# A change to a kernel

A Trainium2 kernel in Tile. Each change is traced through the code before it is run; then its result is given, and at the end why.

## The inputs

From the reference program:

~~~python
D_MODEL = 1024
BATCH = 1
SEQ = 1024
DEPTH = 1
DEC_BATCH = 8
DEC_SEQ = 1
PAST_LEN = 8192
PAGE_SIZE = 128
N_HEADS = 8
HEAD_DIM_K = 128
HEAD_DIM_V = 128
QK_DIM = N_HEADS * HEAD_DIM_K
V_DIM = N_HEADS * HEAD_DIM_V
QKV_DIM = 2 * QK_DIM + V_DIM
SHORT_CONV = 4
CHUNK = 64
CONF_DIM = D_MODEL // 2
CONF_CONV = 31
D_FF = 2816
FFN_CONV = 3
IN_COLS = QKV_DIM + V_DIM + 2 * N_HEADS + 2 * CONF_DIM + 2 * D_MODEL
NORM_EPS = 1e-6
kernel_name = "hybrid_gated_deltanet_conformer_convffn_step"
_first_inputs = setup_inputs
_narrow_inputs = setup_inputs
~~~

The reference program's inputs, by name, type and shape:

~~~text
x_prompt: float32 [1, 1024, 1024]
x_sample: float32 [8, 1, 1024]
state_delta: float32 [1, 8, 8, 128, 128]
state_qkv_conv: float32 [1, 8, 3, 3072]
state_conf_conv: float32 [1, 8, 30, 512]
state_ffn_conv: float32 [1, 8, 2, 5632]
norm_mix_w: float32 [1, 1024]
w_in: float32 [1, 1024, 7184]
conv_qkv_w: float32 [1, 4, 3072]
a_log: float32 [1, 8]
dt_bias: float32 [1, 8]
delta_norm_w: float32 [1, 128]
w_o_delta: float32 [1, 1024, 1024]
conf_conv_w: float32 [1, 31, 512]
conf_conv_b: float32 [1, 512]
conf_ln_w: float32 [1, 512]
conf_ln_b: float32 [1, 512]
w_o_conf: float32 [1, 512, 1024]
w_out: float32 [1, 1024, 1024]
norm_ffn_w: float32 [1, 1024]
w_up: float32 [1, 1024, 5632]
ffn_conv_w: float32 [1, 3, 5632]
ffn_conv_b: float32 [1, 5632]
w_down: float32 [1, 2816, 1024]
norm_final_w: float32 [1024]
~~~

## The kernel

This version passes the check below. Parts that the changes do not touch are left out, as marked.

~~~python
from contextlib import ExitStack
import numpy as np
import concourse.bass as bass
import concourse.tile as tile
from concourse import mybir
F32 = mybir.dt.float32
F32R = mybir.dt.float32r
I32 = mybir.dt.int32
AF = mybir.ActivationFunctionType
ALU = mybir.AluOpType
PSUM = bass.MemoryType.PSUM
DRAM = bass.MemoryType.DRAM
P = 128
D = 1024
KT = D // P
T = 1024
NB = 8
NT = T + NB
TH = 344
NTH = 3
NH = 8
NC = T // P
HB = 32
CONF = 512
CI = CONF // P
CW = 31
SC = 4
FF = 2816
NF = FF // P
FW = 3
EPS = 1e-6
MAGIC = 1597463007.0
QS = float(P) ** -0.5
C_ID = 0
C_ONE = 128
# ... lines 36 to 44 left out
IN_SHAPES = dict(
    xT=(KT, P, NT), wq=(NH, P, KT, P), wk=(NH, P, KT, P), wv=(NH, P, KT, P), wz=(NH, P, KT, P),
    wba=(P, KT, P), wa=(CI, P, KT, P), wb=(CI, P, KT, P), wga=(KT, P, KT, P), wgb=(KT, P, KT, P),
    wod=(KT, P, KT, P), woc=(KT, P, CI, P), wout=(KT, P, KT, P), wup=(2 * NF, P, KT, P), wdn=(NF, P, KT, P),
    const=(P, C_ALL), cqw=(P, NH, 3, SC), ccw=(P, CI, CW), ccv=(P, 3, CI), cfw=(P, 2 * NF, FW), cfb=(P, 2 * NF),
    nrm=(P, 3, KT), dnw=(P, 1), bab=(16, 1), alog=(1, NH),
    sqkv=(NH, P, 3, NB, SC), sconf=(CI, P, NB, CW), sffn=(P, 2 * NF, NB, FW), sdel=(NH, P, NB, P),
)
OUT_SHAPES = dict(
    y=(KT, P, NT), dp=(P, NH, P), qp=(P, 24, SC - 1), cp=(P, CI, CW - 1), fp=(P, 2 * NF, FW - 1),
    ds=(NH, P, NB, P), qs=(NH, P, 3, NB, SC), cs=(CI, P, NB, CW), fs=(P, 2 * NF, NB, FW),
)
def body(tc, I, O):
    nc = tc.nc
    top = ExitStack()
    R = dict(reuse_waits="tile")
    def mul(out, a, b):
        nc.vector.tensor_tensor(out=out, in0=a, in1=b, op=ALU.mult)
    def add(out, a, b):
        nc.vector.tensor_tensor(out=out, in0=a, in1=b, op=ALU.add)
    def sub(out, a, b):
        nc.vector.tensor_tensor(out=out, in0=a, in1=b, op=ALU.subtract)
    def stt(out, a, s, b, op0, op1):
        nc.vector.scalar_tensor_tensor(out=out, in0=a, scalar=s, in1=b, op0=op0, op1=op1)
    def split(hi, lo, x):
# ... lines 70 to 75 stand in the diff
        ap = top.enter_context(tc.tile_pool(name="act", bufs=1, side="left", **R))
        mmp = top.enter_context(tc.tile_pool(name="mmp", bufs=3, space=PSUM, **R))
        const = cp.tile([P, C_N], F32, name="const")
        nc.sync.dma_start(const, I["const"][:, 0:C_N])
        ident = const[:, C_ID:C_ID + P]
        ones = const[:, C_ONE:C_ONE + P]
# ... lines 82 to 86 left out
        nc.sync.dma_start(nrm, I["nrm"])
        th = [(t * TH, TH, TH if t < 2 else T - 2 * TH) for t in range(NTH)]
        def rsqrt(out, x, pool, shape, iters=3):
            t = pool.tile(shape, F32, tag="rs_t", name="rs_t")
            nc.vector.tensor_scalar(out=out.bitcast(I32), in0=x.bitcast(I32), scalar1=-0.5, scalar2=MAGIC,
                                    op0=ALU.mult, op1=ALU.add)
            for _ in range(iters):
                mul(t, out, out)
                stt(t, t, -0.5, x, ALU.mult, ALU.mult)
# ... lines 96 to 109 stand in the diff
        wstate = dict(i=0, ready=[], n=len(wlist))
        def load_w(src, pool, htag="whi", ltag="wlo", bufs=3):
            kt = src.shape[1]
            raw = wp.tile([P, kt, P], F32, tag="wraw", name="wraw")
            nc.sync.dma_start(raw, src)
# ... lines 115 to 121 stand in the diff
                wstate["ready"].append(load_w(wlist[wstate["i"]], wp))
                wstate["i"] += 1
            w = wstate["ready"].pop(0)
            if wstate["i"] < wstate["n"]:
# ... lines 126 to 145 stand in the diff
            x = pool.tile([P, nj], F32, tag="nrm_x", name="nrm_x")
            nc.vector.memset(x, 1.0)
# ... lines 148 to 162 stand in the diff
            for t, (t0, n, _) in enumerate(th):
                xt = xp.tile([P, KT, TH], F32, tag="xt", name="xt")
                acc = xp.tile([P, TH], F32, tag="acc", name="acc")
                for k in range(KT):
                    nc.sync.dma_start(xt[:, k, :], I["xT"][k, :, t0:t0 + n])
                    if k == 0:
                        nc.scalar.activation(acc, xt[:, k, :], AF.Square)
                    else:
                        sq = xp.tile([P, TH], F32, tag="sq", name="sq")
                        nc.scalar.activation(sq, xt[:, k, :], AF.Square)
                        add(acc, acc, sq)
                rb = col_rsqrt(xp, lambda: psn.tile([P, 3], F32, tag="nrm_c", name="nrm_c"),
                               lambda: psn.tile([P, TH], F32, tag="nrm_b", name="nrm_b"), acc, TH, 1.0 / D)
                for k in range(KT):
                    stt(xt[:, k, :], xt[:, k, :], nrm[:, 0, k:k + 1], rb, ALU.mult, ALU.mult)
                    split(hhi[t][:, k, :], hlo[t][:, k, :], xt[:, k, :])
        cqw = cp.tile([P, NH, 3, SC], F32, name="cqw")
        ccw = cp.tile([P, CI, CW], F32, name="ccw")
# ... lines 181 to 184 left out
        for tl, nm in ((cqw, "cqw"), (ccw, "ccw"), (ccv, "ccv"), (dnw, "dnw"), (bab, "bab")):
            nc.sync.dma_start(tl, I[nm])
        nc.sync.dma_start(alog, I["alog"].broadcast_to([P, NH]))
        d_gc = dram.tile([2, NH * NC, P], F32, name="d_gc")
        d_dec = dram.tile([2, NB, NH], F32, name="d_dec")
        d_og = dram.tile([2, NH, P, T], F32, name="d_og")
        d_c = dram.tile([CI, P, T], F32, name="d_c")
        d_ga = dram.tile([KT, P, NT], F32, name="d_ga")
# ... lines 193 to 196 left out
        dp = hs.enter_context(tc.tile_pool(name="dp", bufs=1, side="right", **R))
# ... lines 198 to 204 left out
        hp = hstk.enter_context(tc.tile_pool(name="hp", bufs=1, side="right", **R))
        pst = hs.enter_context(tc.tile_pool(name="pst", bufs=2, space=PSUM, **R))
        psc = hs.enter_context(tc.tile_pool(name="psc", bufs=1, space=PSUM, **R))
        qpo = hp.tile([P, 24, SC - 1], F32, name="qpo")
# ... lines 209 to 211 left out
        def trp():
            return pst.tile([P, 512], F32, tag="tr", name="tr")
        NG = NH * NC
        bcol = hp.tile([P, NH, NC], F32, name="bcol")
        gcc = hp.tile([P, NH, NC], F32, name="gcc")
        gam = hp.tile([P, NH, NC], F32, name="gam")
        eg = hp.tile([P, NH, NC], F32, name="eg")
        gl = hp.tile([P, NH, NC], F32, name="gl")
        def tiles3(todo):
            for t in range(NTH):
# ... lines 222 to 225 left out
        def beta_alpha(bas):
            scr = hp.tile([P, T], F32, tag="vs", name="scr")
            used = dict(n=0)
            cum = hp.tile([P, 3, P], F32, tag="kt", name="cum")
            nc.sync.dma_start(cum.rearrange("p a b -> p (a b)"), I["const"][:, C_TRI:C_ALL])
# ... lines 231 to 235 left out
                return v.rearrange("p (c e) -> p c e", e=sh[-1]) if len(sh) > 1 else v
            btp = trp()
            btv = btp[:, 0:144].rearrange("p (c e) -> p c e", e=16)
# ... lines 239 to 244 stand in the diff
            nc.vector.tensor_copy(bt[0:NB, NC, :], btv[0:NB, NC, :])
            sh = [P, NC + 1, NH]
            be, ab, e, s, s2, pl, g = [carve(NC + 1, NH) for _ in range(7)]
# ... lines 248 to 251 left out
            stt(ab, al, -1.0, al, ALU.mult, ALU.max)
            nc.scalar.activation(e, ab, AF.Exp, scale=-1.0)
            nc.vector.tensor_scalar(out=s, in0=e, scalar1=2.0, scalar2=None, op0=ALU.add)
            nc.vector.reciprocal(out=s2, in_=s)
            mul(s, e, s2)
            mul(s2, s, s)
            nc.vector.tensor_scalar(out=pl, in0=s2, scalar1=1.0 / 17, scalar2=None, op0=ALU.mult)
            for d in (15, 13, 11, 9, 7, 5, 3):
                stt(pl, pl, 1.0 / d, s2, ALU.add, ALU.mult)
            stt(pl, pl, 1.0, s, ALU.add, ALU.mult)
            nc.vector.tensor_scalar(out=e, in0=al, scalar1=0.0, scalar2=None, op0=ALU.max)
# ... lines 263 to 268 stand in the diff
                return p_[:, 0:NG].rearrange("p (c h) -> p h c", h=NH)
            nc.vector.tensor_copy(gcc, csum(mid))
            nc.scalar.activation(gam, csum(tri), AF.Exp)
# ... lines 272 to 277 stand in the diff
                gr = carve(P)[0:NG]
                nc.vector.tensor_copy(gr, rp[0:NG, 0:P])
                nc.sync.dma_start(d_gc[i], gr)
            ad = carve(NH)[0:NB]
            nc.scalar.activation(ad, g[0:NB, NC, :], AF.Exp)
            nc.sync.dma_start(d_dec[0], ad)
            nc.sync.dma_start(d_dec[1], be[0:NB, NC, :])
            for i, dst in enumerate((adec, bdec)):
                nc.sync.dma_start(dst.rearrange("p a b -> p (a b)"),
                                  d_dec[i:i + 1].rearrange("o a b -> o (a b)").broadcast_to([P, NB * NH]))
        def qkv_tile(h, j, dst, sq):
            raw = hp.tile([P, NT], F32, tag="raw", name="raw", bufs=2)
            nc.gpsimd.memset(raw[:, 0:SC - 1], 0.0)
            w = cqw[:, h, j, :]
            def ev(t, ps, t0, n, npr):
                nc.scalar.copy(raw[:, SC - 1 + t0:SC - 1 + t0 + npr], ps[:, 0:npr])
# ... lines 294 to 304 stand in the diff
                if t == 2:
                    nc.scalar.activation(zdec[:, h, :], ps[:, npr:n], AF.Silu)
            tiles3([(next_w(), ev)])
        def glu_tiles(i, extra=()):
            u = hp.tile([P, CW - 1 + T], F32, tag="u", name="u")
            stc = hp.tile([P, NB, CW], F32, tag="stc", name="stc")
            nc.sync.dma_start(stc, I["sconf"][i])
            nc.gpsimd.memset(u[:, 0:CW - 1], 0.0)
            sbs = {}
            def ev_b(t, ps, t0, n, npr):
                sbs[t] = hp.tile([P, TH], F32, tag="sb", name="sb")
                nc.scalar.activation(sbs[t], ps, AF.Sigmoid)
            def ev_a(t, ps, t0, n, npr):
                mul(u[:, CW - 1 + t0:CW - 1 + t0 + npr], ps[:, 0:npr], sbs[t][:, 0:npr])
                if t == 2:
                    mul(stc[:, :, CW - 1], ps[:, npr:n], sbs[t][:, npr:n])
            tiles3(list(extra) + [(next_w(), ev_b), (next_w(), ev_a)])
            nc.gpsimd.tensor_copy(cpo[:, i, :], u[:, T:T + CW - 1])
            return u, stc
        def conf_conv(i, u, stc):
            nc.sync.dma_start(O["cs"][i], stc)
            acc = hp.tile([P, T], F32, tag="cacc", name="cacc")
# ... lines 327 to 333 stand in the diff
            nc.vector.tensor_scalar(out=cdec[:, i, :], in0=cdec[:, i, :], scalar1=ccv[:, 0, i:i + 1], scalar2=None,
                                    op0=ALU.add)
        CP = NT // 4
        def conf_norm():
            for q in range(4):
                t0 = q * CP
                c = hp.tile([P, CI, CP], F32, tag="u", name="c")
                scr = hp.tile([P, 3, CP], F32, tag="cacc", name="cscr")
                hi = hp.tile([P, CI, CP], F32R, tag="raw", name="chh", bufs=2)
                lo = hp.tile([P, CI, CP], F32R, tag="raw", name="cll", bufs=2)
                s, acc, sq = scr[:, 0], scr[:, 1], scr[:, 2]
                npr = min(CP, T - t0)
                nc.sync.dma_start(c[:, :, 0:npr], d_c[:, :, t0:t0 + npr].rearrange("i p t -> p i t"))
                if npr < CP:
                    nc.vector.tensor_copy(c[:, :, npr:CP], cdec)
# ... lines 349 to 354 stand in the diff
                    sub(c[:, i, :], c[:, i, :], mp[:, 0:CP])
# ... lines 356 to 362 stand in the diff
                    split(hi[:, i, :], lo[:, i, :], c[:, i, :])
                for x, v in enumerate((hi, lo)):
                    nc.sync.dma_start(d_ch[x, :, :, t0:t0 + CP].rearrange("i p t -> p i t"), v.bitcast(F32))
        def gate(dst):
            sg = hp.tile([P, NT], F32, tag="sg", name="sg")
            def ev(t, ps, t0, n, npr):
                nc.scalar.activation(sg[:, t0:t0 + n], ps, AF.Sigmoid)
# ... lines 370 to 401 stand in the diff
                for i in range(4):
                    c = half * 4 + i
                    nc.tensor.matmul(gv[:, i, :], kT[:, cs[c]], kT[:, cs[c]], start=True, stop=True)
# ... lines 405 to 410 stand in the diff
            ab = hp.tile([P, HB, HB], F32, tag="ab", name="ab")
            for g in range(4):
                nc.sync.dma_start(ab[HB * g:HB * (g + 1)].rearrange("p i j -> p (i j)"),
# ... lines 414 to 425 stand in the diff
                nc.sync.dma_start(d_x[g::4].rearrange("s b c r -> (b c) s r"), xr[HB * g:HB * (g + 1)])
            dt = hp.tile([P, NC, HB], F32, tag="dt", name="dt")
# ... lines 428 to 444 stand in the diff
                for i in range(4):
# ... lines 446 to 452 stand in the diff
                for half in range(2):
                    g = trp()
                    gv = g.rearrange("p (c i) -> p c i", i=P)
                    for i in range(4):
                        nc.tensor.transpose(gv[:, i, :], src[:, cs[half * 4 + i]], ident)
# ... lines 458 to 463 stand in the diff
            zv = zp[:, 0:256].rearrange("p (c i) -> p c i", i=HB)
# ... lines 465 to 476 stand in the diff
                for e in ev:
# ... lines 478 to 499 stand in the diff
            for c in range(NC):
                if c > 0:
# ... lines 502 to 511 stand in the diff
                if c > 0:
# ... lines 513 to 526 stand in the diff
            mul(x, rqs, rqs)
            stt(x, ms, 1.0 / P, x, ALU.mult, ALU.mult)
# ... lines 529 to 541 stand in the diff
                ol = hp.tile([P, 256], F32R, tag="ol", name="ol")
                sl = slice(256 * qr, 256 * qr + 256)
                stt(og, g, dnw, zT[:, sl], ALU.mult, ALU.mult)
# ... lines 545 to 550 stand in the diff
            nc.sync.dma_start(Sb, I["sdel"][h])
            qd = hp.tile([P, 3, NB], F32, tag="qd", name="qd")
            pr = hp.tile([P, 3, NB, SC], F32, tag="prd", name="prd")
            for j in range(3):
                mul(pr[:, j], sq_[:, j], cqw[:, h, j, :].unsqueeze(1).to_broadcast([P, NB, SC]))
            nc.vector.tensor_reduce(out=qd, in_=pr, op=ALU.add, axis=mybir.AxisListType.X)
            nc.scalar.activation(qd, qd, AF.Silu)
            kq = hp.tile([P, 2, NB], F32, tag="kq", name="kq")
# ... lines 559 to 564 stand in the diff
            nc.vector.tensor_scalar(out=x, in0=ps[:, 0:16], scalar1=EPS, scalar2=None, op0=ALU.add)
            rsqrt(r, x, hp, [P, 16])
            mul(kq[:, 0], qd[:, 1, :], r[:, NB:16])
# ... lines 568 to 573 stand in the diff
            for b in range(NB):
                nc.tensor.matmul(up[:, b, :], Sb[:, b, :], kq[:, :, b], start=True, stop=True)
            vn = hp.tile([P, NB], F32, tag="vnd", name="vnd")
            t2 = hp.tile([P, NB], F32, tag="t2d", name="t2d")
            mul(vn, up[:, :, 0], adec[:, :, h])
            sub(vn, qd[:, 2, :], vn)
            mul(vn, vn, bdec[:, :, h])
# ... lines 581 to 586 stand in the diff
            nc.scalar.copy(vr, vp[0:NB, 0:P])
            nc.sync.dma_start(d_vn[h], vr)
# ... lines 589 to 601 stand in the diff
            r2 = hp.tile([P, NH, NB], F32, name="r2")
            nc.vector.tensor_scalar(out=x2, in0=ps3[:, 0:64], scalar1=1.0 / P, scalar2=EPS, op0=ALU.mult, op1=ALU.add)
# ... lines 604 to 656 stand in the diff
        chi = ogp.tile([P, CI, NT], F32R, name="chi")
        clo = ogp.tile([P, CI, NT], F32R, name="clo")
        oghi = ogp.tile([P, NH, NT], F32R, name="oghi")
        oglo = ogp.tile([P, NH, NT], F32R, name="oglo")
        for i, v in enumerate((chi, clo)):
            nc.sync.dma_start(v.bitcast(F32), d_ch[i].rearrange("i p t -> p i t"))
        for i, v in enumerate((oghi, oglo)):
            nc.sync.dma_start(v[:, :, 0:T].bitcast(F32), d_og[i].rearrange("h p t -> p h t"))
        split(oghi[:, :, T:NT], oglo[:, :, T:NT], ogd)
        def orhs(t):
            t0 = t * TH
            return (lambda k: oghi[:, k, t0:t0 + TH]), (lambda k: oglo[:, k, t0:t0 + TH])
        def crhs(t):
            t0 = t * TH
            return (lambda k: chi[:, k, t0:t0 + TH]), (lambda k: clo[:, k, t0:t0 + TH])
        mhi = [ap.tile([P, KT, TH], F32R, tag=f"ahi{t}", name=f"mhi{t}") for t in range(NTH)]
        mlo = [ap.tile([P, KT, TH], F32R, tag=f"alo{t}", name=f"mlo{t}") for t in range(NTH)]
        for m in range(KT):
            wc, wd_ = next_w(), next_w()
            for t, (t0, n, npr) in enumerate(th):
                sg = ogp.tile([P, TH], F32, tag="sgb", name="sgb", bufs=2)
                nc.sync.dma_start(sg, d_gb[m, :, t0:t0 + n])
                sa = ogp.tile([P, TH], F32, tag="sga", name="sga", bufs=2)
                nc.sync.dma_start(sa, d_ga[m, :, t0:t0 + n])
                ps = mmtile()
                gemm(ps, wc, crhs(t), CI)
                mul(sg, ps, sg)
                ps = mmtile()
                gemm(ps, wd_, orhs(t), KT)
                mul(sa, ps, sa)
                add(sa, sa, sg)
                split(mhi[t][:, m, :], mlo[t][:, m, :], sa)
# ... lines 689 to 691 left out
        rp_ = fst.enter_context(tc.tile_pool(name="res", bufs=1, side="right", **R))
        x1 = [rp_.tile([P, KT, TH], F32, name=f"x1_{t}") for t in range(NTH)]
        nsp = fst.enter_context(tc.tile_pool(name="nsp", bufs=1, side="right", **R))
        mm2 = fst.enter_context(tc.tile_pool(name="mm2", bufs=3, space=PSUM, **R))
        psn2 = fst.enter_context(tc.tile_pool(name="psn2", bufs=1, space=PSUM, **R))
        alt = dict(i=0)
# ... lines 698 to 704 left out
        nacc = [None] * NTH
        def sq_acc(t, src, m, key):
            if m == 0:
                nacc[t] = nsp.tile([P, TH], F32, tag="nacc", name="nacc", bufs=2)
                nc.scalar.activation(nacc[t], src, AF.Square)
            else:
                sq = nsp.tile([P, TH], F32, tag="nsq", name="nsq", bufs=2)
                nc.scalar.activation(sq, src, AF.Square)
                add(nacc[t], nacc[t], sq)
        ost = ExitStack()
        op_ = ost.enter_context(tc.tile_pool(name="op", bufs=2, side="right", **R))
        wo = [None] * KT
        h2hi, h2lo = [None] * NTH, [None] * NTH
        def norm2(t):
            rb = col_rsqrt(nsp, psc_, psb_, nacc[t], TH, 1.0 / D)
            h2hi[t] = ap.tile([P, KT, TH], F32R, tag=f"ahi{t}", name=f"h2hi{t}")
            h2lo[t] = ap.tile([P, KT, TH], F32R, tag=f"alo{t}", name=f"h2lo{t}")
            for k in range(KT):
                hh = nsp.tile([P, TH], F32, tag="hh", name="hh", bufs=2)
                stt(hh, x1[t][:, k, :], nrm[:, 1, k:k + 1], rb, ALU.mult, ALU.mult)
                split(h2hi[t][:, k, :], h2lo[t][:, k, :], hh)
        def load_wo(m):
            wo[m] = load_w(I["wout"][m], wp) if m < 2 else load_w(I["wout"][m], op_, f"oh{m}", f"ol{m}", 1)
        load_wo(0)
        for t, (t0, n, npr) in enumerate(th):
            for m in range(KT):
                if t == 0 and m + 1 < KT:
                    load_wo(m + 1)
                xs = op_.tile([P, TH], F32, tag="xs", name="xs")
                nc.sync.dma_start(xs, I["xT"][m, :, t0:t0 + n])
                ps = mmtile2()
                gemm(ps, wo[m], ((lambda k: mhi[t][:, k, :]), (lambda k: mlo[t][:, k, :])), KT)
                add(x1[t][:, m, :], ps, xs)
# ... lines 738 to 740 left out
        fp_ = fst.enter_context(tc.tile_pool(name="ffn", bufs=1, side="right", **R))
        stf = fp_.tile([P, 2 * NF, NB, FW], F32, name="stf")
        nc.sync.dma_start(stf, I["sffn"])
        cfw = fp_.tile([P, 2 * NF, FW], F32, name="cfw")
        cfb = fp_.tile([P, 2 * NF], F32, name="cfb")
        nc.sync.dma_start(cfw, I["cfw"])
        nc.sync.dma_start(cfb, I["cfb"])
        fpo = fp_.tile([P, 2 * NF, FW - 1], F32, name="fpo")
        G = 2
        ups = [I["wup"][i] for i in range(2 * NF)]
# ... lines 751 to 757 left out
        def up_tile(i, raw, acc):
            get_up(i)
            get_up(i + 1)
            nc.gpsimd.memset(raw[:, 0:FW - 1], 0.0)
            for t, (t0, n, npr) in enumerate(th):
                ps = mmtile2()
                gemm(ps, upw[i], h2rhs(t), KT)
                nc.scalar.copy(raw[:, FW - 1 + t0:FW - 1 + t0 + npr], ps[:, 0:npr])
                nc.scalar.activation(acc[:, t0:t0 + npr], ps[:, 0:npr], AF.Identity, bias=cfb[:, i:i + 1],
                                     scale=cfw[:, i, 2:3])
                if t == 2:
                    nc.scalar.copy(stf[:, i, :, FW - 1], ps[:, npr:n])
            for j in (1, 0):
                stt(acc[:, 0:T], raw[:, j:j + T], cfw[:, i, j:j + 1], acc[:, 0:T], ALU.mult, ALU.add)
# ... lines 772 to 777 left out
        def up_group(g):
            for f in range(G * g, G * g + G):
                raw = fp_.tile([P, FW - 1 + T], F32, tag="rg", name="rg")
# ... lines 781 to 783 left out
                raw = fp_.tile([P, FW - 1 + T], F32, tag="rv", name="rv")
# ... lines 785 to 811 left out
        for t, (t0, n, npr) in enumerate(th):
# ... lines 813 to 815 left out
            rb = col_rsqrt(nsp, psc_, psb_, nacc[t], TH, 1.0 / D)
# ... lines 817 to 875 left out
def _unlayout(r):
# ... lines 877 to 887 left out
    cs = r["cs"].transpose(1, 0, 2, 3)
# ... lines 889 to 908 left out
~~~

## The check

Each version is built for the chip and then run in the instruction-level simulator with its race detector on. The run must end, and the outputs must be finite and agree with the reference within bounds. A version can fail by a data race, a semaphore race, a deadlock, NaN or inf, wrong values, a read of memory that it has not written, or a refusal by the build. The simulator fills memory that was never written with NaN and refuses most reads of bytes that still belong to an earlier tile. Tile gives a tile its slot at its first write; tiles of one tag take their slots in the order in which the code first writes them, while other ready work may be reordered; a deadlock over slots is found when the kernel is built.

## Change 1, to the kernel above

~~~diff
--- before.py
+++ after.py
@@ -70,6 +70,7 @@
         nc.scalar.copy(hi, x)
         sub(lo, x, hi.bitcast(F32))
     with top:
+        top.enter_context(tc.manual_schedule(engines={mybir.EngineType.PE}))
         dram = top.enter_context(tc.tile_pool(name="dram", bufs=1, space=DRAM))
         cp = top.enter_context(tc.tile_pool(name="const", bufs=1, side="left", **R))
         wp = top.enter_context(tc.tile_pool(name="wp", bufs=2, side="left", **R))
@@ -96,14 +97,14 @@
                 stt(out, t, 1.5, out, ALU.add, ALU.mult)
         wlist = [I["wba"]]
         for h in range(NH):
-            if h > 0:
-                wlist.append(I["wz"][h - 1])
             if h % 2 == 0:
                 wlist += [I["wb"][h // 2], I["wa"][h // 2]]
             elif h < NH - 1:
                 wlist += [I["wga"][h - 1], I["wga"][h]]
+            if h > 0:
+                wlist.append(I["wz"][h - 1])
             wlist += [I["wk"][h], I["wq"][h], I["wv"][h]]
-        wlist += [I["wz"][NH - 1], I["wga"][6], I["wga"][7]]
+        wlist += [I["wga"][6], I["wga"][7], I["wz"][NH - 1]]
         wlist += [I["wgb"][m] for m in range(KT)]
         for m in range(KT):
             wlist += [I["woc"][m], I["wod"][m]]
@@ -115,7 +116,8 @@
             hi = pool.tile([P, kt, P], F32R, tag=htag, name="whi", bufs=bufs)
             lo = pool.tile([P, kt, P], F32R, tag=ltag, name="wlo", bufs=bufs)
             with tc.high_priority():
-                split(hi, lo, raw)
+                for k in range(0, kt, 4):
+                    split(hi[:, k:k + 4], lo[:, k:k + 4], raw[:, k:k + 4])
             return hi, lo
         def next_w():
             if not wstate["ready"]:
@@ -126,20 +128,41 @@
                 wstate["ready"].append(load_w(wlist[wstate["i"]], wp))
                 wstate["i"] += 1
             return w
+        bg = []
+        def tick():
+            for job in list(bg):
+                if job["wait"] > 1:
+                    job["wait"] -= 1
+                    continue
+                try:
+                    job["wait"] = next(job["gen"]) or 1
+                except StopIteration:
+                    job["done"] = True
+                    bg.remove(job)
+        def spawn(gen):
+            job = dict(gen=gen, wait=1, done=False)
+            bg.append(job)
+            return job
+        def finish(job):
+            while not job["done"]:
+                tick()
         def gemm(ps, w, rhs, kt, first=True, last=True):
             wh, wl = w
             rh, rl = rhs
+            n = 0
             for k in range(kt):
-                nc.tensor.matmul(ps, wh[:, k, :], rh(k), start=first and k == 0, stop=False)
-                nc.tensor.matmul(ps, wh[:, k, :], rl(k), start=False, stop=False)
-                nc.tensor.matmul(ps, wl[:, k, :], rh(k), start=False, stop=last and k == kt - 1)
+                for lhs, r in ((wh, rh), (wh, rl), (wl, rh)):
+                    nc.tensor.matmul(ps, lhs[:, k, :], r(k), start=first and n == 0, stop=last and n == 3 * kt - 1)
+                    n += 1
+                    if n % 8 == 0:
+                        tick()
         def mmtile():
             return mmp.tile([P, TH], F32, tag="mm", name="mm")
         hhi = [ap.tile([P, KT, TH], F32R, tag=f"ahi{t}", name=f"hhi{t}") for t in range(NTH)]
         hlo = [ap.tile([P, KT, TH], F32R, tag=f"alo{t}", name=f"hlo{t}") for t in range(NTH)]
         def hrhs(t):
             return (lambda k: hhi[t][:, k, :]), (lambda k: hlo[t][:, k, :])
-        def col_rsqrt(pool, ps1, ps2, acc, w, scale):
+        def col_rsqrt_g(pool, ps1, ps2, acc, w, scale):
             nj = -(-w // P)
             ps = ps1()
             r = pool.tile([P, nj], F32, tag="nrm_r", name="nrm_r")
@@ -148,15 +171,25 @@
             for j in range(nj):
                 n = min(P, w - j * P)
                 nc.tensor.matmul(ps[0:n, j:j + 1], acc[:, j * P:j * P + n], ones[:, 0:1], start=True, stop=True)
+            for j in range(nj):
+                n = min(P, w - j * P)
                 nc.vector.tensor_scalar(out=x[0:n, j:j + 1], in0=ps[0:n, j:j + 1], scalar1=scale, scalar2=EPS,
                                         op0=ALU.mult, op1=ALU.add)
             rsqrt(r, x, pool, [P, nj])
+            yield 4
             rb = ps2()
             for j in range(nj):
                 n = min(P, w - j * P)
                 nc.tensor.matmul(rb[:, j * P:j * P + n], r[0:n, j:j + 1].to_broadcast([n, P]), ident[0:n, 0:n],
                                  start=True, stop=True)
             return rb[:, 0:w]
+        def col_rsqrt(*a):
+            g = col_rsqrt_g(*a)
+            while True:
+                try:
+                    next(g)
+                except StopIteration as e:
+                    return e.value
         with ExitStack() as st:
             xp = st.enter_context(tc.tile_pool(name="xp", bufs=2, side="right", **R))
             psn = st.enter_context(tc.tile_pool(name="psn", bufs=1, space=PSUM, **R))
@@ -239,6 +272,7 @@
             for c in range(NC):
                 nc.tensor.transpose(btv[:, c, :], bas[:, c * P:(c + 1) * P], ident[0:16, 0:16])
             nc.tensor.transpose(btv[0:NB, NC, :], bas[:, T:NT], ident[0:16, 0:16])
+            yield 2
             bt = carve(NC + 1, 16)
             nc.vector.memset(bt[:, NC, :], 0.0)
             nc.vector.tensor_copy(bt[:, 0:NC, :], btv[:, 0:NC, :])
@@ -263,6 +297,7 @@
             stt(pl, pl, 2.0, e, ALU.mult, ALU.add)
             stt(g, pl, -1.0, ng.unsqueeze(1).to_broadcast(sh), ALU.mult, ALU.mult)
             gs = g[:, 0:NC, :].rearrange("p c h -> p (c h)")
+            yield 10
             def csum(mat):
                 p_ = trp()
                 nc.tensor.matmul(p_[:, 0:NG], mat, gs, start=True, stop=True)
@@ -272,6 +307,7 @@
             nc.scalar.activation(eg, csum(suf), AF.Exp)
             nc.scalar.activation(gl, csum(ones), AF.Exp)
             nc.vector.tensor_copy(bcol, be[:, 0:NC, :].rearrange("p c h -> p h c"))
+            yield 4
             for i, src in enumerate((gcc, gam)):
                 rp = trp()
                 nc.tensor.transpose(rp[0:NG, 0:P], src.rearrange("p h c -> p (h c)"), ident)
@@ -294,11 +330,12 @@
                 nc.scalar.activation(dst[:, t0:t0 + npr], ps[:, 0:npr], AF.Copy, scale=w[:, 3:4])
                 if t == 2:
                     nc.scalar.copy(sq[:, j, :, SC - 1], ps[:, npr:n])
+                    nc.gpsimd.tensor_copy(qpo[:, 8 * j + h, :], raw[:, T:T + SC - 1])
+                d = dst[:, t0:t0 + npr]
+                for i in (2, 1, 0):
+                    stt(d, raw[:, t0 + i:t0 + i + npr], w[:, i:i + 1], d, ALU.mult, ALU.add)
+                nc.scalar.activation(d, d, AF.Silu)
             tiles3([(next_w(), ev)])
-            for i in (2, 1, 0):
-                stt(dst, raw[:, i:i + T], w[:, i:i + 1], dst, ALU.mult, ALU.add)
-            nc.gpsimd.tensor_copy(qpo[:, 8 * j + h, :], raw[:, T:T + SC - 1])
-            nc.scalar.activation(dst, dst, AF.Silu)
         def z_tile(h, dst):
             def ev(t, ps, t0, n, npr):
                 nc.scalar.activation(dst[:, t0:t0 + npr], ps[:, 0:npr], AF.Silu)
@@ -327,7 +364,9 @@
             nc.scalar.activation(acc, u[:, CW - 1:CW - 1 + T], AF.Identity, bias=ccv[:, 0, i:i + 1],
                                  scale=ccw[:, i, CW - 1:CW])
             for j in range(CW - 1):
-                stt(acc, u[:, j:j + T], ccw[:, i, j:j + 1], acc, ALU.mult, ALU.add)
+                for o in (0, 512):
+                    stt(acc[:, o:o + 512], u[:, j + o:j + o + 512], ccw[:, i, j:j + 1], acc[:, o:o + 512], ALU.mult, ALU.add)
+                    yield
             nc.sync.dma_start(d_c[i], acc)
             mul(stc, stc, ccw[:, i, :].unsqueeze(1).to_broadcast([P, NB, CW]))
             nc.vector.tensor_reduce(out=cdec[:, i, :], in_=stc, op=ALU.add, axis=mybir.AxisListType.X)
@@ -349,6 +388,7 @@
                 add(s, c[:, 0, :], c[:, 1, :])
                 add(s, s, c[:, 2, :])
                 add(s, s, c[:, 3, :])
+                yield 5
                 mp = trp()
                 nc.tensor.matmul(mp[:, 0:CP], meanm, s, start=True, stop=True)
                 for i in range(CI):
@@ -356,7 +396,8 @@
                     nc.scalar.activation(acc if i == 0 else sq, c[:, i, :], AF.Square)
                     if i:
                         add(acc, acc, sq)
-                rb = col_rsqrt(hp, trp, trp, acc, CP, 1.0 / CONF)
+                yield 5
+                rb = yield from col_rsqrt_g(hp, trp, trp, acc, CP, 1.0 / CONF)
                 for i in range(CI):
                     stt(c[:, i, :], c[:, i, :], ccv[:, 1, i:i + 1], rb, ALU.mult, ALU.mult)
                     nc.scalar.activation(c[:, i, :], c[:, i, :], AF.Silu, bias=ccv[:, 2, i:i + 1])
@@ -370,32 +411,36 @@
             tiles3([(next_w(), ev)])
             nc.sync.dma_start(dst, sg)
         cs = [slice(c * P, (c + 1) * P) for c in range(NC)]
-        def delta_a(h, kT, qT):
+        def delta_a(X):
+            h, kT = X["h"], X["kT"]
             d_a = dram.tile([4, NC, HB, HB], F32, tag="d_a", name="d_a", bufs=2)
             d_x = dram.tile([HB, 4, NC, HB], F32, tag="d_x", name="d_x", bufs=2)
-            ssp = trp()
-            for i, src in enumerate((kT, qT)):
-                sq = hp.tile([P, T], F32, tag="ab", name="sq")
-                nc.scalar.activation(sq, src, AF.Square)
-                for c in range(NC):
-                    nc.tensor.matmul(ssp[:, NC * i + c:NC * i + c + 1], sq[:, cs[c]], ones[:, 0:1], start=True, stop=True)
-            ss = hp.tile([P, 16], F32, tag="ss", name="ss")
-            rk = hp.tile([P, 16], F32, tag="rk", name="rk", bufs=2)
-            nc.vector.tensor_scalar(out=ss, in0=ssp[:, 0:16], scalar1=EPS, scalar2=None, op0=ALU.add)
-            rsqrt(rk, ss, hp, [P, 16])
-            sc = hp.tile([P, 4, NC], F32, tag="sc", name="sc", bufs=2)
-            brk, c1, nc1g, rqs = [sc[:, i, :] for i in range(4)]
-            mul(brk, rk[:, 0:NC], bcol[:, h, :])
-            mul(c1, brk, rk[:, 0:NC])
-            stt(nc1g, c1, -1.0, gam[:, h, :], ALU.mult, ALU.mult)
-            nc.vector.tensor_scalar(out=rqs, in0=rk[:, NC:16], scalar1=QS, scalar2=None, op0=ALU.mult)
             gr = hp.tile([P, NC, P], F32, tag="gr", name="gr")
             nc.sync.dma_start(gr.rearrange("p c i -> p (c i)"),
                               d_gc[0, h * NC:(h + 1) * NC].rearrange("c i -> (c i)").unsqueeze(0).broadcast_to([P, T]))
             am = hp.tile([P, NC, P], F32, tag="am", name="am")
+            yield 2
             for c in range(NC):
                 stt(am[:, c, :], gr[:, c, :], gcc[:, h, c:c + 1], M1, ALU.subtract, ALU.max)
+                if c % 2:
+                    yield
             nc.scalar.activation(am, am, AF.Exp, scale=-1.0)
+            sq = hp.tile([P, T], F32, tag="ab", name="sq")
+            nc.scalar.activation(sq, kT, AF.Square)
+            yield 3
+            ssp = trp()
+            for c in range(NC):
+                nc.tensor.matmul(ssp[:, c:c + 1], sq[:, cs[c]], ones[:, 0:1], start=True, stop=True)
+            ss = hp.tile([P, NC], F32, tag="ss", name="ss")
+            rk = hp.tile([P, NC], F32, tag="rk", name="rk")
+            sc = hp.tile([P, 4, NC], F32, tag="sc", name="sc", bufs=2)
+            brk, c1, nc1g, rqs = [sc[:, i, :] for i in range(4)]
+            nc.vector.tensor_scalar(out=ss, in0=ssp[:, 0:NC], scalar1=EPS, scalar2=None, op0=ALU.add)
+            rsqrt(rk, ss, hp, [P, NC])
+            mul(brk, rk, bcol[:, h, :])
+            mul(c1, brk, rk)
+            stt(nc1g, c1, -1.0, gam[:, h, :], ALU.mult, ALU.mult)
+            yield 3
             for half in range(2):
                 g = trp()
                 gv = g.rearrange("p (c i) -> p c i", i=P)
@@ -405,6 +450,7 @@
                 for i in range(4):
                     c = half * 4 + i
                     stt(am[:, c, :], gv[:, i, :], c1[:, c:c + 1], am[:, c, :], ALU.mult, ALU.mult)
+                yield
             for b in range(4):
                 nc.sync.dma_start(d_a[b].rearrange("c i j -> i c j"),
                                   am[HB * b:HB * (b + 1), :, HB * b:HB * (b + 1)])
@@ -414,12 +460,15 @@
                                   d_a.rearrange("b c i j -> (b c) (i j)"))
             xx = hp.tile([P, HB, 8], F32, tag="xx", name="xx")
             nc.gpsimd.tensor_copy(xx.rearrange("p i s -> p (i s)"), X0c)
+            yield 4
             tmp = hp.tile([P, HB, 8], F32, tag="xt", name="xt")
             for j in range(HB - 1):
                 n, s = HB - 1 - j, j // 4 + 1
                 mul(tmp[:, 0:n, 0:s], ab[:, j + 1:HB, j:j + 1].to_broadcast([P, n, s]),
                     xx[:, j:j + 1, 0:s].to_broadcast([P, n, s]))
                 sub(xx[:, j + 1:HB, 0:s], xx[:, j + 1:HB, 0:s], tmp[:, 0:n, 0:s])
+                if j % 2:
+                    yield
             xr = hp.tile([P, 8, HB], F32, tag="xt", name="xr")
             nc.vector.tensor_copy(xr, xx.rearrange("p i s -> p s i"))
             for g in range(4):
@@ -428,17 +477,27 @@
             for b in range(4):
                 nc.sync.dma_start(dt[HB * b:HB * (b + 1)].rearrange("p c r -> p (c r)"),
                                   d_x[:, b].rearrange("i c r -> i (c r)"))
-            return dict(h=h, kT=kT, qT=qT, gr=gr, am=am, dt=dt, d_x=d_x, sc=(brk, c1, nc1g, rqs))
-        def delta_b(X, vT, zT):
-            h, kT, qT, gr, am, dt, d_x = [X[k] for k in ("h", "kT", "qT", "gr", "am", "dt", "d_x")]
+            X.update(gr=gr, am=am, sc=(brk, c1, nc1g, rqs))
+            yield 6
+            X.update(dt=dt, d_x=d_x)
+        def delta_b(X):
+            h, kT, qT, vT = X["h"], X["kT"], X["qT"], X["vT"]
+            while "gr" not in X:
+                yield
+            gr, am = X["gr"], X["am"]
             brk, c1, nc1g, rqs = X["sc"]
             pt = hp.tile([P, NC, P], F32, tag="pt", name="pt")
             for c in range(NC):
                 stt(pt[:, c, :], gr[:, c, :], gcc[:, h, c:c + 1], M2, ALU.subtract, ALU.min)
+                if c % 2:
+                    yield
             nc.scalar.activation(pt, pt, AF.Exp)
             gr2 = hp.tile([P, NC, P], F32, tag="gr", name="gr2")
             nc.sync.dma_start(gr2.rearrange("p c i -> p (c i)"),
                               d_gc[1, h * NC:(h + 1) * NC].rearrange("c i -> (c i)").unsqueeze(0).broadcast_to([P, T]))
+            sq = hp.tile([P, T], F32, tag="oo", name="sq")
+            nc.scalar.activation(sq, qT, AF.Square)
+            yield 2
             for half in range(2):
                 g = trp()
                 gv = g.rearrange("p (c i) -> p c i", i=P)
@@ -446,7 +505,16 @@
                     c = half * 4 + i
                     nc.tensor.matmul(gv[:, i, :], kT[:, cs[c]], qT[:, cs[c]], start=True, stop=True)
                 mul(pt[:, 4 * half:4 * half + 4, :], gv, pt[:, 4 * half:4 * half + 4, :])
+                yield
+            ssp = trp()
+            for c in range(NC):
+                nc.tensor.matmul(ssp[:, c:c + 1], sq[:, cs[c]], ones[:, 0:1], start=True, stop=True)
+            ss = hp.tile([P, NC], F32, tag="ss", name="ss")
+            nc.vector.tensor_scalar(out=ss, in0=ssp[:, 0:NC], scalar1=EPS, scalar2=None, op0=ALU.add)
+            rsqrt(rqs, ss, hp, [P, NC])
+            nc.vector.tensor_scalar(out=rqs, in0=rqs, scalar1=QS, scalar2=None, op0=ALU.mult)
             mul(qT, qT, gr2.rearrange("p c i -> p (c i)"))
+            yield
             kt = hp.tile([P, NC, P], F32, tag="kt", name="kt")
             vs = hp.tile([P, NC, P], F32, tag="vs", name="vs")
             for src, dst, scl in ((vT, vs, brk), (kT, kt, eg[:, h, :])):
@@ -458,6 +526,10 @@
                     for i in range(4):
                         c = half * 4 + i
                         nc.scalar.activation(dst[:, c, :], gv[:, i, :], AF.Copy, scale=scl[:, c:c + 1])
+                    yield 2
+            while "dt" not in X:
+                yield
+            dt, d_x = X["dt"], X["d_x"]
             for b in range(4):
                 nc.sync.dma_start(tt[HB * b:HB * (b + 1), :, HB * b:HB * (b + 1)], d_x[:, b])
             zp = trp()
@@ -465,12 +537,13 @@
             zs = hp.tile([P, NC, HB], F32, tag="zs", name="zs")
             xs = hp.tile([P, NC, HB], F32, tag="xs", name="xs")
             ev, odd = (slice(0, 32), slice(64, 96)), (slice(32, 64), slice(96, 128))
+            nc.vector.transpose(out=xs.rearrange("p c i -> p (c i)"), in_=dt.rearrange("p c i -> p (c i)"))
             for c in range(NC):
                 for e, o in zip(ev, odd):
                     nc.tensor.matmul(zv[e, c, :], am[o, c, e], dt[o, c, :], start=True, stop=True)
-            nc.vector.transpose(out=xs.rearrange("p c i -> p (c i)"), in_=dt.rearrange("p c i -> p (c i)"))
             for e in ev:
                 nc.scalar.activation(zs[e], zv[e], AF.Copy, scale=-1.0)
+            yield 2
             tp_ = trp()
             tv = tp_[:, 0:256].rearrange("p (c i) -> p c i", i=HB)
             for c in range(NC):
@@ -478,22 +551,26 @@
                     nc.tensor.matmul(tv[e, c, :], xs[e, c, :], zs[e, c, :], start=True, stop=True)
             for e, o in zip(ev, odd):
                 nc.scalar.copy(tt[e, :, o], tv[e])
+            yield 2
             t1p = trp()
             t1v = t1p.rearrange("p (c i) -> p c i", i=64)
             z2p = trp()
             z2v = z2p.rearrange("p (c i) -> p c i", i=64)
             for c in range(NC):
                 nc.tensor.transpose(t1v[0:64, c, :], tt[0:64, c, 0:64], ident[0:64, 0:64])
+            for c in range(NC):
                 nc.tensor.matmul(z2v[0:64, c, :], am[64:128, c, 0:64], tt[64:128, c, 64:128], start=True, stop=True)
             t1 = hp.tile([64, NC, 64], F32, tag="zs", name="t1")
             z2 = hp.tile([64, NC, 64], F32, tag="xs", name="z2")
             nc.scalar.copy(t1, t1v[0:64])
             nc.scalar.activation(z2, z2v[0:64], AF.Copy, scale=-1.0)
+            yield 2
             t2p = trp()
             t2v = t2p.rearrange("p (c i) -> p c i", i=64)
             for c in range(NC):
                 nc.tensor.matmul(t2v[0:64, c, :], t1[:, c, :], z2[:, c, :], start=True, stop=True)
             nc.scalar.copy(tt[0:64, :, 64:128], t2v[0:64])
+            yield 2
             S = None
             oo = hp.tile([P, NC, P], F32, tag="oo", name="oo")
             ms = hp.tile([P, NC], F32, tag="ms", name="ms", bufs=2)
@@ -502,10 +579,16 @@
                     pk = psc.tile([P, P], F32, tag="ch", name="pk")
                     nc.tensor.matmul(pk, kT[:, cs[c]], S, start=True, stop=True)
                     stt(vs[:, c, :], pk, nc1g[:, c:c + 1], vs[:, c, :], ALU.mult, ALU.add)
+                    po = psc.tile([P, P], F32, tag="o", name="po")
+                    nc.tensor.matmul(po, qT[:, cs[c]], S, start=True, stop=False)
+                    yield
+                else:
+                    po = psc.tile([P, P], F32, tag="o", name="po")
                 pv = psc.tile([P, P], F32, tag="ch", name="pv")
                 nc.tensor.matmul(pv, tt[:, c, :], vs[:, c, :], start=True, stop=True)
                 vn = hp.tile([P, P], F32, tag="vn", name="vn", bufs=2)
                 nc.scalar.copy(vn, pv)
+                yield
                 psS = psc.tile([P, P], F32, tag="S", name="psS")
                 nc.tensor.matmul(psS, kt[:, c, :], vn, start=True, stop=True)
                 Sn = hp.tile([P, P], F32, tag="S", name="S", bufs=2)
@@ -513,14 +596,12 @@
                     stt(Sn, S, gl[:, h, c:c + 1], psS, ALU.mult, ALU.add)
                 else:
                     nc.vector.tensor_copy(Sn, psS)
-                po = psc.tile([P, P], F32, tag="o", name="po")
-                if c > 0:
-                    nc.tensor.matmul(po, qT[:, cs[c]], S, start=True, stop=False)
                 nc.tensor.matmul(po, pt[:, c, :], vn, start=c == 0, stop=True)
                 S = Sn
                 nc.scalar.copy(oo[:, c, :], po)
                 jk = hp.tile([P, P], F32, tag="jk", name="jk")
                 nc.scalar.activation(jk, po, AF.Square, accum_out=ms[:, c:c + 1])
+                yield
             nc.sync.dma_start(O["dp"][:, h, :], S)
             f = hp.tile([P, NC], F32, tag="f", name="f", bufs=2)
             x = hp.tile([P, NC], F32, tag="fx", name="fx")
@@ -529,13 +610,20 @@
             nc.vector.tensor_scalar(out=x, in0=x, scalar1=EPS, scalar2=None, op0=ALU.add)
             rsqrt(f, x, hp, [P, NC])
             mul(f, f, rqs)
+            yield 4
+            while "zT" not in X:
+                yield
+            zT = X["zT"]
             for qr in range(4):
+                for i in range(2):
+                    c = qr * 2 + i
+                    nc.vector.tensor_scalar(out=oo[:, c, :], in0=oo[:, c, :], scalar1=f[:, c:c + 1], scalar2=None,
+                                            op0=ALU.mult)
+                yield
                 g = trp()[:, 0:256]
                 gv = g.rearrange("p (c i) -> p c i", i=P)
                 for i in range(2):
                     c = qr * 2 + i
-                    nc.vector.tensor_scalar(out=oo[:, c, :], in0=oo[:, c, :], scalar1=f[:, c:c + 1], scalar2=None,
-                                            op0=ALU.mult)
                     nc.tensor.transpose(gv[:, i, :], oo[:, c, :], ident)
                 og = oo[:, 2 * qr:2 * qr + 2, :].rearrange("p c i -> p (c i)")
                 oh = hp.tile([P, 256], F32R, tag="oh", name="oh")
@@ -545,6 +633,7 @@
                 split(oh, ol, og)
                 nc.sync.dma_start(d_og[0, h, :, sl], oh.bitcast(F32))
                 nc.sync.dma_start(d_og[1, h, :, sl], ol.bitcast(F32))
+                yield
         def decode(h, sq_):
             nc.sync.dma_start(O["qs"][h], sq_)
             Sb = hp.tile([P, NB, P], F32, tag="Sb", name="Sb")
@@ -559,6 +648,7 @@
             s2 = hp.tile([P, 2, NB], F32, tag="s2", name="s2")
             r = hp.tile([P, 16], F32, tag="rd", name="rd")
             nc.scalar.activation(s2, qd[:, 0:2, :], AF.Square)
+            yield 3
             ps = trp()
             nc.tensor.matmul(ps[:, 0:16], ones, s2.rearrange("p a b -> p (a b)"), start=True, stop=True)
             x = hp.tile([P, 16], F32, tag="xd", name="xd")
@@ -568,6 +658,7 @@
             stt(kq[:, 1], qd[:, 0, :], QS, r[:, 0:NB], ALU.mult, ALU.mult)
             dk = hp.tile([P, NB], F32, tag="dk", name="dk")
             mul(dk, kq[:, 0], kq[:, 1])
+            yield 4
             ps = trp()
             nc.tensor.matmul(ps[:, 0:NB], ones, dk, start=True, stop=True)
             up = ps[:, 16:32].rearrange("p (b j) -> p b j", j=2)
@@ -581,6 +672,7 @@
             mul(t2, up[:, :, 1], adec[:, :, h])
             mul(od[:, h, :], ps[:, 0:NB], vn)
             add(od[:, h, :], od[:, h, :], t2)
+            yield 3
             vp = trp()
             nc.tensor.transpose(vp[0:NB, 0:P], vn, ident)
             vr = hp.tile([NB, P], F32, tag="vr", name="vr")
@@ -589,13 +681,16 @@
             vb = hp.tile([P, NB, P], F32, tag="vb", name="vb")
             nc.sync.dma_start(vb.rearrange("p h v -> p (h v)"),
                               d_vn[h].rearrange("h v -> (h v)").unsqueeze(0).broadcast_to([P, NB * P]))
+            yield 6
             for b in range(NB):
+                yield
                 nc.scalar.activation(vb[:, b, :], vb[:, b, :], AF.Copy, scale=kq[:, 0, b:b + 1])
                 stt(Sb[:, b, :], Sb[:, b, :], adec[:, b, h:h + 1], vb[:, b, :], ALU.mult, ALU.add)
             nc.sync.dma_start(O["ds"][h], Sb)
         def decode_end():
             so = hp.tile([P, NH, NB], F32, name="so")
             nc.scalar.activation(so, od, AF.Square)
+            yield 3
             ps3 = trp()
             nc.tensor.matmul(ps3[:, 0:64], ones, so.rearrange("p a b -> p (a b)"), start=True, stop=True)
             x2 = hp.tile([P, 64], F32, name="x2")
@@ -604,53 +699,67 @@
             rsqrt(r2.rearrange("p a b -> p (a b)"), x2, hp, [P, 64])
             mul(od, od, r2)
             stt(ogd, od, dnw, zdec, ALU.mult, ALU.mult)
-        prev = None
+        jobs_b, Xs = [], []
+        def chain_b():
+            for h in range(NH):
+                while len(Xs) <= h:
+                    yield
+                yield from delta_b(Xs[h])
+                Xs[h]["done"] = True
+        def wait_b(h):
+            while h >= 0 and not Xs[h].get("done"):
+                tick()
+        zTs = {}
         for h in range(NH):
-            if prev is not None:
-                zT = hp.tile([P, T], F32, tag="zT", name="zT")
-                z_tile(h - 1, zT)
-                delta_b(prev[0], prev[1], zT)
-            conv = None
             if h % 2 == 0:
                 extra = []
                 if h == 0:
                     bas = hp.tile([16, NT], F32, tag="sg", name="bas")
                     def ev_ba(t, ps, t0, n, npr):
                         nc.scalar.activation(bas[:, t0:t0 + n], ps[0:16, :], AF.Identity, bias=bab)
+                        if t == NTH - 1:
+                            spawn(beta_alpha(bas))
                     extra = [(next_w(), ev_ba)]
                 u, stc = glu_tiles(h // 2, extra)
-                conv = (h // 2, u, stc)
+                conv = spawn(conf_conv(h // 2, u, stc))
                 if h == 0:
-                    beta_alpha(bas)
+                    spawn(chain_b())
             elif h < NH - 1:
                 gate(d_ga[h - 1])
                 gate(d_ga[h])
+            if h > 0:
+                wait_b(h - 2)
+                Xs[h - 1]["zT"] = hp.tile([P, T], F32, tag="zT", name="zT")
+                z_tile(h - 1, Xs[h - 1]["zT"])
             sq_ = hp.tile([P, 3, NB, SC], F32, tag="stq", name="stq", bufs=2)
             nc.sync.dma_start(sq_, I["sqkv"][h])
             kT = hp.tile([P, T], F32, tag="kT", name="kT", bufs=2)
             qkv_tile(h, 1, kT, sq_)
+            X = dict(h=h, kT=kT)
+            ja = spawn(delta_a(X))
             qT = hp.tile([P, T], F32, tag="qT", name="qT", bufs=2)
+            X["qT"] = qT
             qkv_tile(h, 0, qT, sq_)
-            X = delta_a(h, kT, qT)
             vT = hp.tile([P, T], F32, tag="vT", name="vT")
             qkv_tile(h, 2, vT, sq_)
-            if conv:
-                conf_conv(*conv)
-            if prev is not None:
-                decode(h - 1, prev[2])
-            prev = (X, vT, sq_)
-        zT = hp.tile([P, T], F32, tag="zT", name="zT")
-        z_tile(NH - 1, zT)
-        delta_b(prev[0], prev[1], zT)
+            X["vT"] = vT
+            Xs.append(X)
+            spawn(decode(h, sq_))
+        gate(d_ga[6])
+        gate(d_ga[7])
+        wait_b(NH - 2)
+        Xs[NH - 1]["zT"] = hp.tile([P, T], F32, tag="zT", name="zT")
+        z_tile(NH - 1, Xs[NH - 1]["zT"])
         nc.sync.dma_start(O["qp"], qpo)
         nc.sync.dma_start(O["cp"], cpo)
-        gate(d_ga[6])
-        gate(d_ga[7])
-        decode(NH - 1, prev[2])
-        conf_norm()
-        decode_end()
+        finish(conv)
+        cn = spawn(conf_norm())
         for m in range(KT):
             gate(d_gb[m])
+        while bg:
+            tick()
+        for _ in decode_end():
+            pass
         hstk.close()
         mst = ExitStack()
         ogp = mst.enter_context(tc.tile_pool(name="ogp", bufs=1, side="right", **R))
~~~

### Trace

1. The diff, hunk by hunk.
 - PE is put under `manual_schedule`.
 - `wlist` is reordered: `wb/wa` or `wga` now come before `wz[h-1]`, and the last `wz` comes after `wga[6..7]`.
 - `load_w` splits in groups of 4 along k.
 - New `bg`, `tick`, `spawn` and `finish` drive generators. `gemm` ticks every 8 matmuls.
 - `col_rsqrt` becomes a generator plus a wrapper.
 - `beta_alpha` gets yields 2, 10, 4.
 - `qkv_tile` runs its convolution per t.
 - `conf_conv`, `conf_norm`, `delta_a`, `delta_b`, `decode` and `decode_end` become generators.
 - `delta_a` computes only the k norms; `delta_b` computes the q norms (tags `oo`, `ss`).
 - The head loop spawns jobs instead of calling them. Among the tags involved: `sg`, `vs`, `kt`, `gr`, `am`, `kT`, `qT`, `vT`, `zT`, `stq`. Among the DRAM tiles involved: `d_gc`, `d_a`, `d_x`, `d_og`.

2. Weight order. At h=0 the list is wba, wb0, wa0, wk0, wq0, wv0. The calls are `next_w()` for `ev_ba`, then b, a, and qkv with j=1, 0, 2. At h=1: wga0, wga1, wz0, then k, q, v; the code calls gate, gate, z_tile, qkv. At the tail: wga6, wga7, wz7, then wgb; the code calls gate 6, gate 7, z_tile 7, then the gb gates. The order matches.

3. `load_w` split: kt is 8 or 4 (`woc`, CI=4). The ranges 0:4 and 4:8 cover both.

4. `gemm`: `first and n == 0` starts the group and `n == 3 * kt - 1` stops it. For kt=8 that is 24 matmuls, so ticks fall at n=8, 16, 24: three per gemm. Background matmuls land between a group's matmuls on PE, but in other PSUM tiles. Two live tiles never share a bank, so a background `first_mm` does not clear the open group's bits; the Trainium skill limits that clear to the output's own bank.

5. `qkv_tile` per t: for t=0 the taps read `raw[:, t0+i : t0+i+npr]` with i ≤ 2, so columns 0 to 345. Columns 0..2 come from the memset and 3..346 from `ev` at t=0. For t=1 the lowest column is 344, already written at t=0 or t=1. This closes on `raw[:, SC - 1 + t0:SC - 1 + t0 + npr]`. The `qpo` copy at t=2 reads 1024..1026, written by that same t=2 copy (npr=336, columns 691..1026).

6. The order in which code is emitted now depends on tick counts. Dependencies follow emission order, so every reader must be emitted after its writer. Does `beta_alpha` write `d_gc` before `delta_a(0)` reads it?
 - `tiles3` loops t outermost, and its todo list is `list(extra) + [b, a]`. The body of that loop is left out; the call `ev(t, ps, t0, n, npr)` after each gemm is the only form its signature and `sbs[t]` use suggest.
 - `ev_ba` at t=2 runs `spawn(beta_alpha(bas))` after the ba gemm. Two gemms remain at t=2 (b and a): 6 ticks.
 - h=0 takes neither `elif` nor `if h > 0`, so the next ticks come from `qkv_tile(h, 1, kT, sq_)`: 3 gemms, 9 ticks. Total 15.
 - Then `spawn(delta_a(X))`, whose wait of 1 makes it run on tick 16.

7. `beta_alpha` by hand, using `job["wait"] = next(gen) or 1`. It starts with wait=1, so tick 1 runs to `yield 2`. Tick 2 lowers the wait to 1; tick 3 runs to `yield 10`. Ticks 4 to 12 are nine decrements, leaving 1; tick 13 runs the csums, exps and `bcol`, reaching `yield 4`. Ticks 14, 15, 16 lower 4 to 1. Tick 17 runs the tail with `nc.sync.dma_start(d_gc[i], gr)`. So both halves of `d_gc` are written at tick 17.

8. `delta_a(0)` on tick 16: before its first `yield 2` it emits `nc.sync.dma_start(gr..., d_gc[0, h * NC:(h + 1) * NC]...)`. That read comes one tick before the write. No guard such as `while ... not in X` stands before it, and `spawn` does not wait on `beta_alpha`. The `bg` order (beta_alpha, conf_conv, chain_b, delta_a) would help only within one tick.

9. Could another write to `d_gc` precede it? The printed code has `d_gc = dram.tile([2, NH * NC, P], ...)` and the single writer in `beta_alpha`. `d_gc` is a fresh tile, so the read at tick 16 has no earlier writer to depend on. Later emission of the write gives a WAR edge, which fixes the wrong order in place. The other reader, `gr2` from `d_gc[1]`, comes in `delta_b`, much later, after `"gr" in X`. `gcc` is written at tick 13 and read by `delta_a` at tick 18, so that read is in order.

10. Is the count sensitive to tiles3? If `ev` ran before its gemm there would be no `ps` to read. If `ev` were delayed by one gemm, 3 ticks of spawning delay would move `beta_alpha` later still, worsening the order. The printed `for t in range(NTH)` outer loop fixes the six remaining ticks at t=2.

11. Remaining places, briefly.
 - `bas` (tag `sg`): its last reads are the transposes at tick 1, before `gate` at h=1.
 - `scr` (tag `vs`) and `cum` (tag `kt`) are last used at tick 17; chain_b's `delta_b(0)` waits for `gr`, set near tick 49, so no reuse cycle.
 - `vT(0)`: its transposes are emitted near ticks 59 to 62, while `vT(1)` is first written after 33+18+9+18=78 ticks.
 - `u`: conf_conv(0) takes 60 yields from about tick 7, ending near 67; h=2 starts after tick 87.
 - `kT` with two slots: `wait_b(h - 2)` finishes the older `delta_b` first.
 - `zT` with one slot: `wait_b(h - 2)` again precedes the new tile.

12. Weighing. The misorder of step 8 is in emission, so it holds on every schedule: the DMA into `gr` for head 0 takes DRAM bytes of a tile that has not been written. With memory filled by NaN, the values would also poison `am`, but the read itself comes first. The build might instead reject a tile read before its first write, or stall on the slot, which leaves some weight on H and D. The forecast is a failure by a read of unwritten memory at `delta_a`'s load from `d_gc[0]`.

Verdict before the run: it reads memory that it has not written, or goes out of bounds (chance of passing: 10 in 100).

### Result

The version produced NaN or inf.

~~~text
NonfiniteError: d_gc_344 has 131072 nan elements, 100%
~~~

## Trying a fix

Step 8 found it: the 131072 NaN elements of `d_gc_344` are the 128 by 1024 broadcast that `delta_a(0)` reads from `d_gc[0]`. A repair must hold that load until `beta_alpha` has finished; waiting inside `delta_a` does so whatever the tick counts.

~~~diff
--- before.py
+++ after.py
@@ -414,4 +414,6 @@
         def delta_a(X):
             h, kT = X["h"], X["kT"]
+            while not jobs_b[0]["done"]:
+                yield
             d_a = dram.tile([4, NC, HB, HB], F32, tag="d_a", name="d_a", bufs=2)
             d_x = dram.tile([HB, 4, NC, HB], F32, tag="d_x", name="d_x", bufs=2)
@@ -719,5 +721,5 @@
                         nc.scalar.activation(bas[:, t0:t0 + n], ps[0:16, :], AF.Identity, bias=bab)
                         if t == NTH - 1:
-                            spawn(beta_alpha(bas))
+                            jobs_b.append(spawn(beta_alpha(bas)))
                     extra = [(next_w(), ev_ba)]
                 u, stc = glu_tiles(h // 2, extra)
~~~

`done` is set only after `beta_alpha` has emitted both writes of `d_gc`, so the load of `gr` gets a writer to depend on. `delta_a(0)` moves one tick, from 16 to 17; the last reads of `am` in `delta_b(0)` then fall on the tick where `delta_a(1)` writes the next `am`, but `chain_b` runs earlier in `bg`. No tile is added. A slot cycle or a second ordering slip that the NaN hid remains the main risk. Chance of passing: 82 in 100.

The patched version passed the check.

The run confirms that holding `delta_a` until `beta_alpha` is done removes the NaN; the patched version was not run on a chip. The patch cures the fault. A repair need not hold the load until `beta_alpha` has finished, as the try says: it is enough that the write of `d_gc[0]` is emitted first. The ticks that the forecast names, for the start of `delta_a(0)` and for `am`, rest on the left-out body of `tiles3`. `decode` still reads `adec` and `bdec` with only tick counts to keep it behind their writes, and `"zT"` enters `Xs` before `z_tile` writes it; both could take a flag.

## Why change 1 failed

The rule that decides comes from the code: `bg` jobs emit instructions in tick order, so a reader emitted before its writer has no write to depend on. In the kernel before the change, `beta_alpha(bas)` was called whole before the first `delta_a`, so the order needed no flag.

A chip would be harmed too (not run): the emitted program loads `gr` before `d_gc` is written, so head 0 would use whatever DRAM held.

The trace in hindsight. The forecast was right in its cause; steps 6 to 8 decided it. It missed in the kind of failure, which the end of step 12 gives as "a failure by a read of unwritten memory" and the verdict repeats: the load does read bytes that nothing had written, but the run stopped on NaN in the data read, not on a refusal of unwritten bytes. Step 11 also dates `cum` too late: the printed lines of tick 17 use carves and `ident`, and the last csums are emitted on tick 13; nothing rests on this.

Steps 6 and 10 rested on the left-out body of `tiles3`; the message fits the order they assumed. The doubts in step 12 about a refusal by the build or a stall on a slot are settled: the version was built and ran. The tag checks of step 11 bear up: a deadlock over slots is found at the build, which the failing version passed, and the patched version keeps those tags and passes.

To carry over. When straight calls become generators advanced by ticks, count for each tile, in DRAM or on the chip, that one job writes and another reads, the tick that emits the write and the tick that emits the read of those bytes. Where no flag makes the reader yield until the write is emitted, and the code does not make sure of the write before it starts the reader (as `finish(conv)` does before `conf_norm` is spawned), the order rests on tick counts and, within one tick, on the order of the jobs in `bg`.
